# A change to a kernel

A Trainium2 kernel in Tile for eight cores. Each change is traced through the code before it is run; then its result is given, and at the end why.

## The inputs

From the reference program:

~~~python
D_MODEL = 1024
BATCH = 1
SEQ = 256
DEPTH = 2
MEM_LEN = 256
ATTN_HEADS = 8
ATTN_WIDTH = D_MODEL // 2
ATTN_HEAD_DIM = ATTN_WIDTH // ATTN_HEADS
POOL_GROUPS = 4
POOL_WIDTH = D_MODEL // 4
POOL_GROUP_DIM = POOL_WIDTH // POOL_GROUPS
POOL_WINDOWS = (2, 4, 8, 16)
CONV_GROUPS = 4
CONV_WIDTH = D_MODEL // 4
CONV_K = 3
MIX_WIDTH = ATTN_WIDTH + POOL_WIDTH + CONV_WIDTH
IN_SPLIT_WIDTHS = (ATTN_WIDTH, ATTN_WIDTH, ATTN_WIDTH, POOL_WIDTH, CONV_WIDTH, CONV_WIDTH, CONV_WIDTH)
IN_PROJ_WIDTH = sum(IN_SPLIT_WIDTHS)
DILATED_BRANCHES = ((128, 1), (512, 4), (2048, 16))
MAX_WINDOW = 2048
Q_BLOCK = 128
NEG_INF = -1e30
REL_BUCKETS = 32
REL_MAX_DIST = 128
XATTN_HEADS = 4
XATTN_HEAD_DIM = 128
XATTN_WIDTH = XATTN_HEADS * XATTN_HEAD_DIM
D_FF_DENSE = 2816
N_EXPERTS = 8
TOP_K = 2
D_FF_EXPERT = 3584
N_DENSE = (DEPTH + 1) // 2
N_MOE = DEPTH // 2
EPS = 1e-6
kernel_name = "hybrid_dilated_pool_conv_moe_trunk"
_drawn_inputs = setup_float32
def setup_float32(seed: int = 0) -> dict:
    key = jax.random.key(0)
    ks = jax.random.split(key, 24)
    f32 = jnp.float32
    def w(k, shape, fan_in):
        return jax.random.normal(k, shape, f32) * (fan_in ** -0.5)
    def gain(k, shape):
        return 1.0 + 0.02 * jax.random.normal(k, shape, f32)
    return {
        "x": jax.random.normal(ks[0], (BATCH, SEQ, D_MODEL), f32),
        "mem": jax.random.normal(ks[1], (BATCH, MEM_LEN, D_MODEL), f32),
        "rel_bias": 0.5 * jax.random.normal(ks[2], (REL_BUCKETS, ATTN_HEADS), f32),
        "mem_norm_g": gain(ks[3], (D_MODEL,)),
        "mix_norm_g": gain(ks[4], (DEPTH, D_MODEL)),
        "w_in": w(ks[5], (DEPTH, D_MODEL, IN_PROJ_WIDTH), D_MODEL),
        "conv_w": w(ks[6], (DEPTH, CONV_K, CONV_WIDTH), CONV_K),
        "pool_w": w(ks[7], (DEPTH, POOL_GROUPS, POOL_GROUP_DIM, POOL_GROUP_DIM), POOL_GROUP_DIM),
        "pool_scale": gain(ks[8], (DEPTH, POOL_WIDTH)) + 0.1 * jax.random.normal(ks[9], (DEPTH, POOL_WIDTH), f32),
        "w_out": w(ks[10], (DEPTH, MIX_WIDTH, D_MODEL), MIX_WIDTH),
        "xattn_norm_g": gain(ks[11], (DEPTH, D_MODEL)),
        "wq_x": w(ks[12], (DEPTH, D_MODEL, XATTN_WIDTH), D_MODEL),
        "wkv_x": w(ks[13], (DEPTH, D_MODEL, 2 * XATTN_WIDTH), D_MODEL),
        "wo_x": w(ks[14], (DEPTH, XATTN_WIDTH, D_MODEL), XATTN_WIDTH),
        "ffn_norm_g": gain(ks[15], (DEPTH, D_MODEL)),
        "w13_dense": w(ks[16], (N_DENSE, D_MODEL, 2 * D_FF_DENSE), D_MODEL),
        "w2_dense": w(ks[17], (N_DENSE, D_FF_DENSE, D_MODEL), D_FF_DENSE),
        "router_w": w(ks[18], (N_MOE, D_MODEL, N_EXPERTS), D_MODEL),
        "w13_moe": w(ks[19], (N_MOE, N_EXPERTS, D_MODEL, 2 * D_FF_EXPERT), D_MODEL),
        "w2_moe": w(ks[20], (N_MOE, N_EXPERTS, D_FF_EXPERT, D_MODEL), D_FF_EXPERT),
        "final_norm_g": gain(ks[21], (D_MODEL,)),
    }
def setup_float32(seed=0):
    import zlib
    import numpy as np
    out = dict(_drawn_inputs(seed))
    spreads = {}
    factors = {'mem_norm_g': 4.799, 'xattn_norm_g': 8.0, 'final_norm_g': 7.555, 'ffn_norm_g': 3.043}
    for name, (base, spread) in spreads.items():
        noise = np.random.default_rng([zlib.crc32(name.encode()), seed]).standard_normal(out[name].shape)
        drawn = base * np.exp(spread * noise) if base else spread * noise
        out[name] = __import__('jax').numpy.asarray(drawn.astype(out[name].dtype))
    for name, factor in factors.items():
        out[name] = (out[name] * factor).astype(out[name].dtype)
    return out
def setup_inputs():
    return {k: jnp.asarray(v).astype(jnp.bfloat16) for k, v in setup_float32(0).items()}
~~~

## The kernel

This version passes the check below. Parts that the changes do not touch are left out, as marked.

~~~python
import numpy as np
import concourse.bass as bass
from concourse import mybir
BF = mybir.dt.bfloat16
F16 = mybir.dt.float16
F32 = mybir.dt.float32
AF = mybir.ActivationFunctionType
OP = mybir.AluOpType
AX = mybir.AxisListType
C8 = ("core_a", "core_b", "hbm")
C4 = ("core_a", "core_b")
G8 = [list(range(8))]
def input_shard_spec():
    return {
        "x": (None, C8, None),
        "rel_bias": (None, C8),
        "conv_w": (None, None, C8),
        "pool_w": (None, C4, None, "hbm"),
        "pool_scale": (None, C8),
        "wkv_x": (None, None, C8),
        "w2_dense": (None, C8, None),
        "w13_moe": (None, C8, None, None),
        "w2_moe": (None, C8, None, None),
    }
def _consts():
# ... lines 26 to 36 left out
    A = np.zeros((4, 128, 3, 128), np.float32)
    for g, w in enumerate((2, 4, 8, 16)):
        M = np.zeros((256, 256))
# ... lines 40 to 46 left out
def kernel(tc, ins, outs):
    nc = tc.nc
    ins = {k: v[tuple(slice(None) for _ in v.shape)] for k, v in ins.items()}
# ... lines 50 to 54 left out
    beta_d = nc.dram_tensor("beta_scratch", [1, 512], F32)
    x, mem = ins["x"], ins["mem"]
    import contextlib
    st = contextlib.ExitStack()
    cpool = st.enter_context(tc.sbuf_pool(name="cst", bufs=1))
    epool = st.enter_context(tc.sbuf_pool(name="exch", bufs=1))
    work = st.enter_context(tc.sbuf_pool(name="work", bufs=1))
    work2 = st.enter_context(tc.sbuf_pool(name="work2", bufs=3))
    psy = st.enter_context(tc.psum_pool(name="psy", bufs=4))
    pss = st.enter_context(tc.psum_pool(name="pss", bufs=4))
    ring = st.enter_context(tc.sbuf_pool(name="ring", bufs=27, reuse_waits="tile"))
    def T(shape, dt, name, pool=cpool, **k):
        return pool.tile(shape, dt, name=name, **k)
    def PS(shape=(128, 512), dt=F32, name="ps"):
        return pss.tile(list(shape), dt, name=name, tag="ps")
    def PY(shape=(128, 512), dt=F32, name="py"):
        return psy.tile(list(shape), dt, name=name, tag="py")
    def R(n, name, dt=BF):
        return ring.tile([128, 2048], dt, name=name, tag="w")[:, 0:n]
    SYNC = mybir.DependencyInfo(mybir.DependencyClass.Sync, mybir.DependencyReason.DATA)
    NOSYNC = mybir.DependencyInfo(mybir.DependencyClass.NoSync, mybir.DependencyReason.DATA)
    stream, sizes = [], []
    limit = [500000]
    def wload(out, in_):
        i = nc.sync.dma_start(out=out, in_=in_)
        n = 1 if out.shape[-1] >= 256 else 2
        for d in out.shape:
            n *= d
        sizes.append(n)
        k, tot = len(stream), n
        while k > 0 and tot <= limit[0]:
            k -= 1
            tot += sizes[k]
        if tot > limit[0] and k >= 0 and k < len(stream):
            tc.add_manual_dep(i.ins, stream[k].ins.name, SYNC, reason="throttle")
        stream.append(i)
        return i
    ordered = {}
    ET = mybir.EngineType
    PINNED = (ET.PE, ET.DVE, ET.Activation, ET.SP)
    def pin():
        bb = nc.cur_bb.bb
        start = ordered.get(bb.name, (0, {}))
        prev = start[1]
        ins_ = bb.instructions
        for i in ins_[start[0]:]:
            if i.engine in PINNED:
                if i.engine in prev:
                    tc.add_manual_dep(i, prev[i.engine], NOSYNC, reason="program order")
                prev[i.engine] = i.name
        ordered[bb.name] = (len(ins_), prev)
    arf = [T([128, 8, 256], F16, f"arf{l}", epool) for l in range(2)]
    x_tok = work.tile([128, 2, 1024], F16, name="x_tok", tag="psend")[0:32, 0].bitcast(BF)
    rel = T([34, 1], BF, "rel")
    nc.vector.memset(rel[:], 1.0)
    nc.sync.dma_start(out=x_tok, in_=x[0])
    nc.sync.dma_start(out=rel[0:32], in_=ins["rel_bias"])
    oh = T([34, 512], BF, "oh")
    nc.scalar.dma_start(out=oh[:], in_=oh_d[:, :])
    grm = T([16, 128], BF, "grm")
    nc.scalar.dma_start(out=grm[:], in_=ins["mix_norm_g"].rearrange("l (j p) -> (l j) p", p=128))
    wz = T([128, 512], BF, "wz")
    nc.vector.memset(wz[:], 0.0)
    onesb = T([128, 128], BF, "onesb")
    nc.vector.memset(onesb[:], 1.0)
    eps = T([128, 1], F32, "eps")
    nc.vector.memset(eps[:], 1e-6)
    gr = T([48, 128], BF, "gr")
    gm = T([8, 128], BF, "gm")
    nc.sync.dma_start(out=gm[:], in_=ins["mem_norm_g"].rearrange("(j p) -> j p", p=128))
    cw = T([128, 2, 3], BF, "cw")
    psc = T([128, 2], BF, "psc")
    pw = T([64, 2, 32], BF, "pw")
    rw = T([128, 8, 8], BF, "rw")
    ohp = T([8, 1], F32, "ohp")
    pid = nc.sync.partition_id()
    W = {}
    wi = [ins["w_in"][l].rearrange("(j p) c -> p j c", p=128) for l in range(2)]
    def load_win(l):
        ta = R(8 * 256, "wia").rearrange("p (j c) -> p j c", j=8)
        tb = R(8 * 96, "wib").rearrange("p (j c) -> p j c", j=8)
        W["in", l] = ta, tb
        for t, o, src, n in [(ta, 0, pid * 64, 64), (ta, 64, 512 + pid * 64, 64),
                             (tb, 0, 2048 + pid * 32, 32), (tb, 32, 2304 + pid * 32, 32), (tb, 64, 1792 + pid * 32, 32),
                             (ta, 128, 1024 + pid * 64, 64), (ta, 192, 1536 + (pid // 2) * 64, 64)]:
            wload(t[:, :, o:o + n], wi[l][:, :, bass.ds(src, n)])
    def load_mix(l):
        t = R(1024, "wout")
        W["out", l] = t
        wo = ins["w_out"][l]
        wload(t[0:64], wo[bass.ds(pid * 64, 64), :])
        wload(t[64:96], wo[bass.ds(512 + pid * 32, 32), :])
        wload(t[96:128], wo[bass.ds(768 + pid * 32, 32), :])
    def load_xat(l):
        src = ins["wq_x"][l].rearrange("(j p) c -> p j c", p=128)
        W["q", l] = []
        for g in range(2):
            t = R(2048, "wq").rearrange("p (j c) -> p j c", j=4)
            W["q", l] += [t[:, j] for j in range(4)]
            for j in range(0, 4, 2):
                wload(t[:, j:j + 2], src[:, 4 * g + j:4 * g + j + 2])
        src = ins["wo_x"][l].rearrange("(j p) c -> p j c", p=128)
        W["o", l] = []
        for g in range(2):
            t = R(2048, "wo").rearrange("p (j c) -> p j c", j=2)
            W["o", l] += [t[:, j] for j in range(2)]
            for j in range(2):
                wload(t[:, j], src[:, 2 * g + j])
    def load_dense():
        wd = ins["w13_dense"][0].rearrange("(j p) c -> p j c", p=128)
        W["13"] = []
        for j in range(0, 8, 2):
            t = R(1408, "w13d").rearrange("p (j s c) -> p j s c", j=2, s=2)
            W["13"] += [t[:, 0], t[:, 1]]
            for h in range(2):
                wload(t[:, :, h], wd[:, j:j + 2, bass.ds(2816 * h + pid * 352, 352)])
        w2s = ins["w2_dense"][0]
        W["2"] = []
        for f in range(3):
            n = 128 if f < 2 else 96
            if f != 1:
                t = R(2048 if f == 0 else 1024, "w2d")
            W["2"].append(t[:, 1024 * (f == 1):1024 * (f == 1) + 1024])
            wload(W["2"][f][:n], w2s[128 * f:128 * f + n])
    NB, CAP, WX = 14, 256, 7
    wg = ins["w13_moe"][0, 0].rearrange("(j p) c -> p j c", p=128)
    w2 = ins["w2_moe"][0, 0].rearrange("(f p) c -> p f c", p=128)
    blocks = []
    extra = []
    def load_blocks(n):
        for b in range(len(blocks), min(NB, len(blocks) + n)):
            if extra and b >= 8:
                tg, tu, t2 = (extra.pop(0) for _ in range(3))
            else:
                tg, tu, t2 = R(2048, "tg"), R(2048, "tu"), R(2048, "t2")
            if b >= 5:
                limit[0] = 1500000
            tg = tg.rearrange("p (j c) -> p j c", j=8)
            tu = tu.rearrange("p (j c) -> p j c", j=8)
            t2 = t2.rearrange("p (f c) -> p f c", f=2)
            blocks.append((tg, tu, t2))
            for j in range(0, 8, 4):
                wload(tg[:, j:j + 4], wg[:, j:j + 4, 256 * b:256 * b + 256])
            for j in range(0, 8, 4):
                wload(tu[:, j:j + 4], wg[:, j:j + 4, 3584 + 256 * b:3584 + 256 * b + 256])
            for f in range(2):
                wload(t2[:, f], w2[:, 2 * b + f])
    memt = R(2048, "memt").rearrange("p (a d) -> p a d", a=2)
    ms = mem[0].rearrange("(a p) d -> p a d", p=128)
    for a in range(2):
        wload(memt[:, a], ms[:, a])
    load_win(0)
    Ap = T([128, 3, 128], F16, "Ap")
    wload(Ap[:], A_d[bass.ds(pid // 2, 1)].rearrange("o p a b -> p (o a) b"))
    wkv = R(2048, "wkv").rearrange("p (l j c) -> p l j c", l=2, j=8)
    def load_kv(l):
        src = ins["wkv_x"][l].rearrange("(j p) c -> p j c", p=128)
        for j in range(0, 8, 4):
            wload(wkv[:, l, j:j + 4], src[:, j:j + 4])
    load_kv(0)
    load_mix(0)
    load_xat(0)
    load_dense()
    load_kv(1)
    nc.sync.dma_start(out=ohp[:], in_=eye_d[:, bass.ds(pid, 1)])
    nc.sync.dma_start(out=rw[:], in_=ins["router_w"][0].rearrange("(j p) e -> p j e", p=128))
    mh = R(2048, "mh", F16).rearrange("p (j m) -> p j m", j=8)
    ml = R(2048, "ml", F16).rearrange("p (j m) -> p j m", j=8)
    id32 = T([128, 128], F32, "id32")
    nc.gpsimd.memset(id32[:], 0.0)
    nc.gpsimd.affine_select(out=id32[:], in_=id32[:], compare_op=OP.not_equal, fill=1.0, base=0,
                            pattern=[[-1, 128]], channel_multiplier=1)
    jb = T([128, 128], BF, "jb")
    nc.gpsimd.memset(jb[:], 0.0)
    nc.gpsimd.affine_select(out=jb[:], in_=jb[:], compare_op=OP.not_equal, fill=1.0, base=-127,
                            pattern=[[1, 128]], channel_multiplier=1)
    idb = T([128, 128], BF, "idb")
    nc.vector.tensor_copy(idb[:], id32[:])
    ones_d = T([128, 128], BF, "ones_d")
    nc.vector.memset(ones_d[:], 1.0 / 1024)
# ... lines 235 to 237 left out
    nc.vector.memset(ones32[:], 1.0)
    iota1 = T([128, CAP], F32, "iota1")
    nc.gpsimd.iota(iota1[:], pattern=[[1, CAP]], base=1, channel_multiplier=0, allow_small_or_imprecise_dtypes=True)
    tri = T([128, 128], BF, "tri")
    nc.gpsimd.memset(tri[:], 1.0)
    nc.gpsimd.affine_select(out=tri[:], in_=tri[:], compare_op=OP.is_gt, fill=0.0, base=0,
                            pattern=[[1, 128]], channel_multiplier=-1)
    def E(name, shape=(128, 8, 256), dt=F16):
        return T(list(shape), dt, name, epool)
# ... lines 247 to 257 left out
    incs = {}
    def send(dst, src, **kw):
        incs[id(dst)] = cc.remote_dma_broadcast_einops(dst[:], src, remote_sem=sem[id(dst)], **kw)
    def AG(dst, src):
        send(dst, src, repeat="R p f -> S p R f")
    def A2A(dst, src):
        send(dst, src, rearrange="R p S f -> S p R f")
    def recv(dst):
        cc.wait_inc(sem[id(dst)], incs[id(dst)], acquire=[dst[:]])
    LNEXP, TANH = "natural_log_exp_and_others", "exp_and_others"
    def table(name):
        nc.scalar.preload_act_table_set(name)
    nc.gpsimd.dma_start(out=gr[0:16], in_=ins["xattn_norm_g"].rearrange("l (j p) -> (l j) p", p=128))
    nc.gpsimd.dma_start(out=gr[16:32], in_=ins["ffn_norm_g"].rearrange("l (j p) -> (l j) p", p=128))
    nc.gpsimd.dma_start(out=gr[32:40], in_=ins["final_norm_g"].rearrange("(j p) -> j p", p=128))
    def tiny_loads():
        with nc.allow_non_contiguous_dma("tiny"):
            nc.gpsimd.dma_start(out=cw[96:128], in_=ins["conv_w"].rearrange("l k c -> c l k"))
            nc.gpsimd.dma_start(out=psc[64:96], in_=ins["pool_scale"].rearrange("l c -> c l"))
            nc.gpsimd.dma_start(out=pw[:], in_=ins["pool_w"].rearrange("l o c d -> c (l o) d"))
    def warm(n):
        if n:
            t = PS((128, 512), F32, "warm")
        for i in range(n):
            nc.tensor.matmul(t[:], lhsT=onesb[:], rhs=wz[:], start=True, stop=True)
    warm2 = warm
    table(LNEXP)
    warm(4)
    X = T([128, 8, 32], F32, "X")
    xps = PS((128, 8, 32), BF, "xps")
    for j in range(8):
        nc.tensor.transpose(xps[:, j], x_tok[:, 128 * j:128 * j + 128], idb[:32, :32])
    bps = PS((1, 512), F32, "bps")
    nc.tensor.matmul(bps[:], lhsT=rel[:], rhs=oh[:], start=True, stop=True)
    gps = PS((128, 64), BF, "gps")
    nc.tensor.transpose(gps[:, 0:16], grm[:], idb[:16, :16])
    nc.vector.tensor_copy(X[:], xps[:])
    G = T([128, 7, 8], F32, "G")
    class Norm:
        def __init__(self, gi, split=False):
            self.gi, self.split = gi, split
            self.sq = work.tile([128, 8, 32], BF, name="sq")
            self.xg = work.tile([128, 8, 32], F32, name="xg")
            if split:
                self.xq = work.tile([128, 8, 2, 32], BF, name="xq")
        def squares(self, h):
            k = slice(4 * h, 4 * h + 4)
            nc.scalar.activation(self.sq[:, k], X[:, k], AF.Square)
        def gains(self, h):
            k = slice(4 * h, 4 * h + 4)
            nc.vector.tensor_mul(self.xg[:, k], X[:, k], G[:, self.gi, k].unsqueeze(2).broadcast_to([128, 4, 32]))
            if self.split:
                nc.scalar.copy(self.xq[:, k, 0], self.xg[:, k])
        def low(self, h):
            if self.split:
                k = slice(4 * h, 4 * h + 4)
                nc.vector.tensor_sub(self.xq[:, k, 1], self.xg[:, k], self.xq[:, k, 0])
        def half(self, h):
            self.squares(h)
            self.gains(h)
        def root(self, col=False):
            ps = PS((128, 32), F32, "nps")
            for j in range(8):
                nc.tensor.matmul(ps[:], lhsT=ones_d[:], rhs=self.sq[:, j], start=j == 0, stop=j == 7)
            r = work.tile([128, 32], F32, name="rstd")
            nc.scalar.activation(r[:], ps[:], AF.Ln, bias=eps[:], scale=1.0)
            nc.scalar.activation(r[:], r[:], AF.Exp, scale=-0.5)
            self.r = r
            if col:
                return self.column()
            return r
        def column(self):
            ps = PS((32, 1), F32, "ncol")
            for j in range(8):
                nc.tensor.matmul(ps[:], lhsT=self.sq[:, j], rhs=ones_d[:, 0:1], start=j == 0, stop=j == 7)
            c = work.tile([32, 1], F32, name="rcol")
            nc.scalar.activation(c[:], ps[:], AF.Ln, bias=eps[:32], scale=1.0)
            nc.scalar.activation(c[:], c[:], AF.Exp, scale=-0.5)
            return c
        def apply(self, hi, col=False):
            c = self.root(col)
            nc.vector.tensor_mul(hi, self.xg[:], self.r[:].unsqueeze(1).broadcast_to([128, 8, 32]))
            return c
    def copy_out(o, ps, q):
        i = ps[:].rearrange("p j (s t) -> p j s t", s=8)
        if q % 2:
            nc.scalar.copy(o[:, 2 * q:2 * q + 2], i)
        else:
            nc.vector.tensor_copy(o[:, 2 * q:2 * q + 2], i)
    def partial_out(mm, nf):
        snd = work.tile([128, 8, 256], F16, name="psend", tag="psend")
        o = snd[:].rearrange("p s (j t) -> p j s t", j=8)
        pss_ = [PY((128, 2, 256), F32, "part") for _ in range(4)]
        for f in range(nf):
            for q in range(4):
                for j in range(2):
                    mm(2 * q + j, f, pss_[q][:, j], dict(start=f == 0 and j == 0, stop=f == nf - 1 and j == 1))
        for q in range(4):
            copy_out(o, pss_[q], q)
        return snd
    def reduce_in(dst, nrm):
        recv(dst)
        for h in range(2):
            ps = PS((128, 128), F32, "rsum")
            for r in range(8):
                nc.tensor.matmul(ps[:], lhsT=idh[:], rhs=dst[:, r, 128 * h:128 * h + 128], start=r == 0, stop=r == 7)
            nc.vector.tensor_add(X[:, 4 * h:4 * h + 4], X[:, 4 * h:4 * h + 4], ps[:].rearrange("p (j t) -> p j t", j=4))
            nrm.squares(h)
        for h in range(2):
            nrm.gains(h)
    def softmax_rows(ps, P, segs, name, filler=None):
        n = len(segs)
        mx = work.tile([128, n], F32, name=name + "mx")
        sm = work.tile([128, n], F32, name=name + "sm")
        for i, (a, b) in enumerate(segs):
            nc.vector.reduce_max(mx[:, i:i + 1], ps[:, a:b], axis=AX.X, negate=True)
        for i, (a, b) in enumerate(segs):
            nc.scalar.activation(P[:, a:b], ps[:, a:b], AF.Exp, bias=mx[:, i:i + 1], scale=1.0, accum_out=sm[:, i:i + 1])
        if filler:
            filler()
        nc.vector.reciprocal(sm[:], sm[:])
        for i, (a, b) in enumerate(segs):
            nc.vector.tensor_scalar(P[:, a:b], P[:, a:b], sm[:, i:i + 1], None, OP.mult)
    psc32 = T([128, 2], F32, "psc32")
    cw32 = T([128, 2, 3], F32, "cw32")
    Bh = T([128, 384], BF, "Bh")
    Bl = T([128, 384], BF, "Bl")
    B32 = T([128, 384], F32, "B32")
    Gm = T([128, 8], F32, "Gm")
    mr = T([128, 256], F32, "mr")
    def bias_row():
        brow = arf[0][:].rearrange("p a f -> p (a f)")[0:1, 0:1024].bitcast(F32)
        nc.vector.tensor_copy(brow, bps[:])
        nc.gpsimd.dma_start(out=beta_d[:, :], in_=brow)
    def bias_load():
        bt = beta_d[:, :].tensor
        nc.gpsimd.dma_start(out=B32[:, 0:128], in_=bass.AP(bt, 128, [[1, 128], [1, 128]]))
        nc.gpsimd.dma_start(out=B32[:, 128:384], in_=bass.AP(bt, 0, [[1, 128], [1, 256]]))
        tiny_loads()
    def bias_split():
        nc.vector.tensor_copy(Bh[:], B32[:])
        nc.vector.tensor_sub(Bl[:], B32[:], Bh[:])
    def mem_stats():
        msq = arf[0][:].rearrange("p a f -> p (a f)")[:, 1024:2048].bitcast(BF)
        ssq = T([128, 2], F32, "ssq")
        for a in range(2):
            nc.scalar.activation(msq, memt[:, a], AF.Square, accum_out=ssq[:, a:a + 1])
        nc.scalar.activation(ssq[:], ssq[:], AF.Ln, bias=eps[:], scale=1.0 / 1024)
        nc.scalar.activation(ssq[:], ssq[:], AF.Exp, scale=-0.5)
        return ssq
    def mem_split(js, dve=()):
        ts = {j: PY((128, 2, 256), BF, "mps") for j in js if j % 2 == 0}
        for j in js:
            for a in range(2):
                nc.tensor.transpose(ts[j & 6][:, j % 2, 128 * a:128 * a + 128], memt[:, a, 128 * j:128 * j + 128], idb[:])
        for j in js:
            if j in dve:
                nc.vector.tensor_scalar(mh[:, j], ts[j & 6][:, j % 2], Gm[:, j:j + 1], None, OP.mult)
            else:
                nc.scalar.activation(mh[:, j], ts[j & 6][:, j % 2], AF.Copy, scale=Gm[:, j:j + 1])
            if j % 2:
                for i in (j - 1, j):
                    nc.vector.scalar_tensor_tensor(ml[:, i], ts[j - 1][:, i % 2], Gm[:, i:i + 1], mh[:, i], OP.mult, OP.subtract)
    def mem_rstd(ssq):
        mps = PS((128, 256), F32, "mps2")
        for a in range(2):
            dg = work2.tile([128, 128], F32, name="dg")
            nc.vector.tensor_scalar(dg[:], id32[:], ssq[:, a:a + 1], None, OP.mult)
            nc.tensor.matmul(mps[:, 128 * a:128 * a + 128], lhsT=ones32[:], rhs=dg[:], start=True, stop=True)
        nc.scalar.copy(mr[:], mps[:])
    kps = {}
    def kv_mm(l):
        kp = PY((128, 256), F32, "kp")
        kps[l] = kp
        for j in range(8):
            nc.tensor.matmul(kp[:], lhsT=wkv[:, l, j], rhs=mh[:, j], start=j == 0, stop=False)
            nc.tensor.matmul(kp[:], lhsT=wkv[:, l, j], rhs=ml[:, j], start=False, stop=j == 7)
    def kv_send(l):
        sk = work.tile([128, 2, 256], F16, name="sk")
        k32 = work.tile([128, 256], F32, name="k32", tag="k32")
        nc.vector.tensor_mul(k32[:], kps[l][:], mr[:])
        nc.scalar.copy(sk[:, 0], k32[:])
        nc.vector.tensor_sub(sk[:, 1], k32[:], sk[:, 0])
        AG(akv[l], sk[:].rearrange("p h m -> p (h m)"))
    V = {}
    def vtrans(l):
        av = akv[l][:].rearrange("p r (h m) -> p r h m", h=2)
        vt = T([128, 2, 4, 128], F16, f"v{l}")
        V[l] = vt
        for a in range(2):
            ps = PY((128, 4, 128), F16, "vps")
            for h in range(4):
                nc.tensor.transpose(ps[:, h], av[:, 4 + h, 0, 128 * a:128 * a + 128], idh[:])
            nc.scalar.copy(vt[:, a], ps[:])
    def mixer_send(l, nrm):
        xn = work.tile([128, 8, 32], F16, name="xn")
        nrm.apply(xn[:])
        AG(axn[l], xn[:].rearrange("p j t -> p (j t)"))
    def mixer(l, bg_end):
        xa = axn[l][:].rearrange("p r (j t) -> p r j t", j=8)
        wa, wb = W["in", l]
        warm(6 if l else 0)
        recv(axn[l])
        q16 = work.tile([64, 256], F16, name="q16")
        k16 = work.tile([64, 256], F16, name="k16")
        for a in range(2):
# ... lines 464 to 466 left out
            if a == 0:
                nc.vector.tensor_scalar(q16[:, 0:128], qk[0:64], 0.125, None, OP.mult)
                nc.vector.tensor_copy(k16[:, 0:128], qk[64:128])
            else:
                nc.scalar.activation(q16[:, 128:256], qk[0:64], AF.Copy, scale=0.125)
                nc.scalar.copy(k16[:, 128:256], qk[64:128])
        cb = PS((96, 256), F32, "cb")
        for j in range(8):
            nc.tensor.matmul(cb[:], lhsT=wb[:, j], rhs=xa[:, :, j], start=j == 0, stop=j == 7)
        if l == 0:
# ... lines 477 to 479 left out
            nc.vector.tensor_copy(cw32[96:128], cw[96:128])
        lg = PY((128, 384), F32, "lg")
        nc.tensor.matmul(lg[:], lhsT=jb[:], rhs=Bh[:], start=True, stop=False)
        nc.tensor.matmul(lg[:], lhsT=jb[:], rhs=Bl[:], start=False, stop=False)
        nc.tensor.matmul(lg[:, 0:128], lhsT=q16[:, 0:128], rhs=k16[:, 0:128], start=False, stop=False)
        nc.tensor.matmul(lg[:, 128:384], lhsT=q16[:, 128:256], rhs=k16[:], start=False, stop=True)
        cS = work.tile([128, 256], F32, name="cS")
        hS = work.tile([128, 256], F32, name="hS")
        bS = work.tile([128, 256], F32, name="bS")
# ... lines 489 to 491 left out
        up = work.tile([128, 258], F32, name="up")
# ... lines 493 to 501 left out
        P = work.tile([128, 384], F16, name="P")
        v16 = work.tile([128, 2, 64], F16, name="v16")
        uh = work.tile([128, 2, 64], F16, name="uh")
        ul = work.tile([128, 2, 64], F16, name="ul")
        mx = work.tile([128, 2], F32, name="atmx")
        sm = work.tile([128, 2], F32, name="atsm")
        yc = work.tile([128, 256], F32, name="yc")
# ... lines 509 to 521 left out
        yt = work.tile([128, 256], F16, name="yt")
# ... lines 523 to 530 left out
        ph = work.tile([64, 256], F16, name="ph")
        pl = work.tile([64, 256], F16, name="pl")
        nc.scalar.copy(ph[:], pp[:])
        nc.vector.tensor_sub(pl[:], pp[:], ph[:])
        PT = work.tile([128, 384], F16, name="PT")
# ... lines 536 to 557 left out
        nrm = Norm(2 + l, split=True)
        reduce_in(arw[l], nrm)
        return nrm
    def xattn(l, nrm, nxt):
# ... lines 562 to 574 left out
        q32 = work.tile([128, 4, 32], F32, name="q32")
        nc.vector.scalar_tensor_tensor(q32[:], ps[:], 128 ** -0.5, r[:].unsqueeze(1).broadcast_to([128, 4, 32]), OP.mult, OP.mult)
        qh = work.tile([128, 4, 32], F16, name="qh")
        ql = work.tile([128, 4, 32], F16, name="ql")
# ... lines 579 to 587 left out
        P = work.tile([128, 256], F16, name="xP")
# ... lines 589 to 595 left out
        PT = work.tile([128, 2, 128], F16, name="xPT")
# ... lines 597 to 602 left out
        o16 = work.tile([128, 4, 32], F16, name="o16")
        nc.vector.tensor_copy(o16[:], op[:])
        for g in range(2):
# ... lines 606 to 611 left out
            nxt.half(g)
    def swiglu_tile(gu, h_out, tmp):
        nc.scalar.activation(tmp, gu[0], AF.Tanh, scale=0.5)
        nc.vector.scalar_tensor_tensor(tmp, tmp, 1.0, gu[0], OP.add, OP.mult)
        nc.vector.scalar_tensor_tensor(h_out, tmp, 0.5, gu[1], OP.mult, OP.mult)
    def dense_ffn(bg, nrm):
        hn = work.tile([128, 8, 32], F16, name="hn")
# ... lines 619 to 625 left out
        H = work.tile([128, 3, 256], F16, name="Hd")
        for f in range(3):
# ... lines 628 to 633 left out
            tmp = work2.tile([128, 256], F32, name="sgt")
            swiglu_tile((gu[:n, 0], gu[:n, 1]), H[:n, f], tmp[:n])
        def mm(j, f, o, fl):
            n = 128 if f < 2 else 96
            nc.tensor.matmul(o, lhsT=W["2"][f][:n, 128 * j:128 * j + 128], rhs=H[:n, f], **fl)
# ... lines 639 to 642 left out
        nrm = Norm(1)
        reduce_in(arf[0], nrm)
        return nrm
    def moe(nrm):
        hn = work.tile([128, 8, 32], F16, name="hn")
        rcol = nrm.apply(hn[:], col=True)
# ... lines 649 to 674 left out
        hT = work.tile([128, 2, 1024], F16, name="hT", tag="psend")
# ... lines 676 to 686 left out
        gus = [PS((128, 2, CAP), F32, "gu") for _ in range(3)]
# ... lines 688 to 690 left out
        agf = agt[:].rearrange("e r t -> e (r t)")
        gc = PY((128, 2), F32, "gc")
        for a in range(2):
            nc.tensor.matmul(gc[:, a:a + 1], lhsT=agf[:, 128 * a:128 * a + 128], rhs=ohp[:], start=a == 0, stop=a == 1)
        mk = T([128, 2], BF, "mk")
        nc.vector.tensor_scalar(mk[:], gc[:], 0.0, None, OP.is_gt)
        gcol = T([128, 2], F16, "gcol")
        nc.scalar.copy(gcol[:], gc[:])
        pp = PY((128, 2), F32, "pos")
        nc.tensor.matmul(pp[:], lhsT=tri[:], rhs=mk[:], start=True, stop=False)
        nc.tensor.matmul(pp[:, 1:2], lhsT=onesb[:], rhs=mk[:, 0:1], start=False, stop=True)
        pm = T([128, 2], F32, "pm")
        nc.vector.scalar_tensor_tensor(pm[:], pp[:], 1.0, mk[:], OP.add, OP.mult)
        cps = PY((1, 1), F32, "cps")
        for a in range(2):
            nc.tensor.matmul(cps[:], lhsT=mk[:, a:a + 1], rhs=onesb[:, 0:1], start=a == 0, stop=a == 1)
        cnt_i = T([1, 1], mybir.dt.int32, "cnt_i")
        nc.vector.tensor_scalar(cnt_i[:], cps[:], 1.0, None, OP.max)
        Sg = arw[1][:, 0:2].bitcast(BF)
        hg = axn[0][:].bitcast(BF)
        for a in range(2):
            nc.vector.tensor_scalar(Sg[:, a], iota1[:], pm[:, a:a + 1], None, OP.is_equal)
        cnt2_f = T([1, 1], F32, "cnt2_f")
        nc.vector.tensor_scalar(cnt2_f[:], cps[:], 128.5, 255.0, OP.is_gt, OP.mult)
        cnt2_i = T([1, 1], mybir.dt.int32, "cnt2_i")
        nc.vector.tensor_scalar(cnt2_i[:], cnt2_f[:], 1.0, None, OP.add)
        cnt4_i = T([1, 1], mybir.dt.int32, "cnt4_i")
        nc.vector.tensor_scalar(cnt4_i[:], cnt2_f[:], 511.0 / 255.0, 1.0, OP.mult, OP.add)
        cnt = nc.tensor.value_load(cnt_i[:], min_val=1, max_val=256)
        sr, sr2 = nc.tensor.shape_register(0), nc.tensor.shape_register(1)
        nc.tensor.move_shape([sr], [[(1, cnt)]])
        srs = []
        for eng in (nc.vector, nc.scalar):
            c = eng.value_load(cnt_i[:], min_val=1, max_val=256)
            srs.append(eng.shape_register(0))
            eng.move_shape([srs[-1]], [[(CAP, 2), (1, c)]])
        def cols_copy(q, out, in_):
            r = srs[q % 2]
            out, in_ = out.shape_from_register(r), in_.shape_from_register(r)
            if q % 2:
                nc.scalar.activation(out, in_, AF.Copy)
            else:
                nc.vector.tensor_copy(out, in_)
        for h in range(4):
            ps = PY((128, 2, CAP), F32, "hgp")
            for j in range(2):
                for a in range(2):
                    nc.tensor.matmul(ps[:, j].shape_from_register(sr), lhsT=hT[:, a, 256 * h + 128 * j:256 * h + 128 * j + 128],
                                     rhs=Sg[:, a].shape_from_register(sr), start=j == 0 and a == 0, stop=j == 1 and a == 1)
            cols_copy(h, hg[:, 2 * h:2 * h + 2], ps[:])
        c4 = nc.tensor.value_load(cnt4_i[:], min_val=1, max_val=512)
        nc.tensor.move_shape([sr2], [[(1, c4)]])
        def scatter_matrix():
            ps = PS((128, 512 + 8), BF, "swp")
            for c in range(2):
                for a in range(2):
                    nc.tensor.transpose(ps[:, 256 * c + 128 * a:256 * c + 128 * a + 128], Sg[:, a, 128 * c:128 * c + 128], idb[:])
            nc.scalar.copy(Sc, ps[:, 0:512].rearrange("p (c t) -> p c t", c=2))
            ps = PS((128, 2), F32, "gsp")
            for c in range(2):
                for a in range(2):
                    nc.tensor.matmul(ps[:, c:c + 1], lhsT=Sg[:, a, 128 * c:128 * c + 128], rhs=gcol[:, a:a + 1], start=a == 0, stop=a == 1)
            nc.scalar.copy(gslot[:], ps[:])
        Sc = arw[1][:, 4:6].bitcast(BF)
        gslot = T([128, 2], F32, "gslot")
        pend = []
        def down():
            b, f, H = pend.pop(0)
            last = b == NB - 1 and f == 1
            for h in range(2):
                nc.tensor.matmul(acc[0][h][:], lhsT=H[:, 0:128], rhs=blocks[b][2][:, f, 512 * h:512 * h + 512],
                                 start=False, stop=last)
            for h in range(2):
                nc.tensor.matmul(acc[1][h][:].shape_from_register(sr2), lhsT=H[:, 128:256],
                                 rhs=blocks[b][2][:, f, 512 * h:512 * h + 512].shape_from_register(sr2), start=False, stop=last)
            if f == 1:
                pin()
                load_blocks(1)
        for b in range(NB):
            tg, tu, t2 = blocks[b]
            for f in range(2):
                gu = gus[(2 * b + f) % 3]
                for s, t in enumerate((tg, tu)):
                    for j in range(8):
                        nc.tensor.matmul(gu[:, s].shape_from_register(sr), lhsT=t[:, j, 128 * f:128 * f + 128],
                                         rhs=hg[:, j].shape_from_register(sr), start=j == 0, stop=j == 7)
                if b == 0 and f == 1:
                    acc = [[PY((128, 512), F32, f"acc{c}{h}") for h in range(2)] for c in range(2)]
                    for t in acc[0] + acc[1]:
                        nc.tensor.matmul(t[:], lhsT=onesb[:], rhs=wz[:], start=True, stop=False)
                tmp = work2.tile([128, 256], F32, name="sgt")
                H = work2.tile([128, CAP], BF, name="Hm")
                swiglu_tile((gu[:, 0], gu[:, 1]), H[:], tmp[:])
                if len(pend) == 2:
                    down()
                if b == 2 and f == 0:
                    scatter_matrix()
                pend.append((b, f, H))
        warm2(2)
        down()
        warm2(1)
        down()
        c2 = nc.tensor.value_load(cnt2_i[:], min_val=1, max_val=256)
        sr3 = nc.tensor.shape_register(2)
        nc.tensor.move_shape([sr3], [[(1, c2)]])
        wide = []
        for eng in (nc.vector, nc.scalar):
            c = eng.value_load(cnt2_i[:], min_val=1, max_val=256)
            wide.append(eng.shape_register(2))
            eng.move_shape([wide[-1]], [[(1, c)]])
        Yh = axn[1][:].rearrange("p (c a) f -> p c (a f)", c=2)
        for c in range(2):
            for q in range(2):
                for h in range(2):
                    o, i = Yh[:, c, 512 * h + 256 * q:512 * h + 256 * q + 256], acc[c][h][:, 256 * q:256 * q + 256]
                    if c:
                        o, i = o.shape_from_register(wide[h]), i.shape_from_register(wide[h])
                    if h:
                        nc.scalar.activation(o, i, AF.Copy, scale=gslot[:, c:c + 1])
                    else:
                        nc.vector.tensor_scalar(o, i, gslot[:, c:c + 1], None, OP.mult)
        snd = arw[0]
        so = snd[:].rearrange("p s (j t) -> p j s t", j=8)
        for q in (0, 2, 1, 3):
            ps = PS((128, 2, 256), F32, "part")
            for j in range(2):
                k = slice(256 * q + 128 * j, 256 * q + 128 * j + 128)
                nc.tensor.matmul(ps[:, j], lhsT=Yh[:, 0, k], rhs=Sc[:, 0], start=j == 0, stop=False)
                nc.tensor.matmul(ps[:, j].shape_from_register(sr3), lhsT=Yh[:, 1, k], rhs=Sc[:, 1].shape_from_register(sr3),
                                 start=False, stop=j == 1)
            i = ps[:].rearrange("p j (s t) -> p j s t", s=8)
            (nc.scalar.copy if q in (2, 3) else nc.vector.tensor_copy)(so[:, 2 * q:2 * q + 2], i)
        A2A(arf[1], snd[:])
        table(LNEXP)
        warm(WX)
        nrm = Norm(6)
        reduce_in(arf[1], nrm)
        return nrm
    nc.vector.tensor_copy(G[:, 0:2], gps[:, 0:16].rearrange("p (n j) -> p n j", j=8))
    bias_row()
    nrm = Norm(0)
    for h in range(2):
        nrm.half(h)
    mixer_send(0, nrm)
    bias_load()
    gmps = PS((128, 64), BF, "gmps")
    nc.tensor.transpose(gmps[:, 0:8], gm[:], idb[:8, :8])
    nc.vector.tensor_copy(Gm[:], gmps[:, 0:8])
    mem_split(range(6), dve=(4, 5))
    ssq = mem_stats()
    warm(5)
    pin()
    def mixer_end():
        grps = PS((128, 64), BF, "grps")
        nc.tensor.transpose(grps[:, 8:48], gr[0:40], idb[:40, :40])
        nc.vector.tensor_copy(G[:, 2:7], grps[:, 8:48].rearrange("p (n j) -> p n j", j=8))
        mem_split((6, 7))
        kv_mm(0)
        kv_send(0)
    nrm = mixer(0, mixer_end)
    pin()
    nxt = Norm(4)
    xattn(0, nrm, nxt)
    pin()
    rw32 = T([128, 8, 8], F32, "rw32")
    def bg_dense():
        kv_mm(1)
        kv_send(1)
        nc.vector.tensor_copy(rw32[:], rw[:])
    load_win(1)
    load_mix(1)
    load_xat(1)
    nrm = dense_ffn(bg_dense, nxt)
    pin()
    load_blocks(6)
    mixer_send(1, nrm)
    nrm = mixer(1, lambda: None)
    pin()
    load_blocks(1)
    nxt = Norm(5)
    xattn(1, nrm, nxt)
    pin()
    fl = lambda t: t.rearrange("p a f -> p (a f)").bitcast(BF)
    extra += [fl(ahn[0][:]), fl(arf[0][:]), fl(akv[0][:, 0:4])]
    load_blocks(3)
    nrm = moe(nxt)
    fn = work.tile([128, 8, 32], BF, name="fn")
    nrm.apply(fn[:])
    fo = work.tile([128, 1024], BF, name="msq2", tag="msq2")[0:32]
    for q in range(4):
        fp = PS((32, 256), BF, "fps")
        for j in range(2):
            nc.tensor.transpose(fp[:, 128 * j:128 * j + 128], fn[:, 2 * q + j], idb[:])
        (nc.scalar.copy if q % 2 else nc.vector.tensor_copy)(fo[:, 256 * q:256 * q + 256], fp[:])
        AG(afin[q], fo[:, 256 * q:256 * q + 256])
    for q in range(4):
        recv(afin[q])
        eng = nc.scalar if q % 2 else nc.sync
        eng.dma_start(out=outs[0][0].rearrange("(r p) f -> p r f", r=8)[:, :, 256 * q:256 * q + 256], in_=afin[q])
    pin()
    st.close()
~~~

## The check

Each version is built for the chip and then run in the instruction-level simulator with its race detector on. The run must end, and the outputs must be finite and agree with the reference within bounds. A version can fail by a data race, a semaphore race, a deadlock, NaN or inf, wrong values, a read of memory that it has not written, or a refusal by the build. The simulator fills memory that was never written with NaN and refuses most reads of bytes that still belong to an earlier tile. Tile gives a tile its slot at its first write; tiles of one tag take their slots in the order in which the code first writes them, while other ready work may be reordered; a deadlock over slots is found when the kernel is built.

## Change 1, to the kernel above

~~~diff
--- before.py
+++ after.py
@@ -120,15 +120,19 @@
     eps = T([128, 1], F32, "eps")
     nc.vector.memset(eps[:], 1e-6)
     gr = T([48, 128], BF, "gr")
-    gm = T([8, 128], BF, "gm")
-    nc.sync.dma_start(out=gm[:], in_=ins["mem_norm_g"].rearrange("(j p) -> j p", p=128))
+    gm = T([128, 8], BF, "gm")
+    nc.sync.dma_start(out=gm[:], in_=ins["mem_norm_g"].rearrange("(p j) -> p j", j=8))
     cw = T([128, 2, 3], BF, "cw")
     psc = T([128, 2], BF, "psc")
     pw = T([64, 2, 32], BF, "pw")
-    rw = T([128, 8, 8], BF, "rw")
+    rw = work.tile([128, 1024], BF, name="rw", tag="msq2")[0:8].rearrange("j (p e) -> j p e", e=8)
     ohp = T([8, 1], F32, "ohp")
+    W = {}
+    memt = R(2048, "memt").rearrange("p (a d) -> p a d", a=2)
+    ms = mem[0].rearrange("(a p) d -> p a d", p=128)
+    for a in range(2):
+        wload(memt[:, a], ms[:, a])
     pid = nc.sync.partition_id()
-    W = {}
     wi = [ins["w_in"][l].rearrange("(j p) c -> p j c", p=128) for l in range(2)]
     def load_win(l):
         ta = R(8 * 256, "wia").rearrange("p (j c) -> p j c", j=8)
@@ -199,25 +203,19 @@
                 wload(tu[:, j:j + 4], wg[:, j:j + 4, 3584 + 256 * b:3584 + 256 * b + 256])
             for f in range(2):
                 wload(t2[:, f], w2[:, 2 * b + f])
-    memt = R(2048, "memt").rearrange("p (a d) -> p a d", a=2)
-    ms = mem[0].rearrange("(a p) d -> p a d", p=128)
-    for a in range(2):
-        wload(memt[:, a], ms[:, a])
     load_win(0)
     Ap = T([128, 3, 128], F16, "Ap")
     wload(Ap[:], A_d[bass.ds(pid // 2, 1)].rearrange("o p a b -> p (o a) b"))
     wkv = R(2048, "wkv").rearrange("p (l j c) -> p l j c", l=2, j=8)
     def load_kv(l):
-        src = ins["wkv_x"][l].rearrange("(j p) c -> p j c", p=128)
-        for j in range(0, 8, 4):
-            wload(wkv[:, l, j:j + 4], src[:, j:j + 4])
+        wload(wkv[:, l].rearrange("p j c -> p (j c)"), ins["wkv_x"][l].rearrange("(p j) c -> p (j c)", j=8))
     load_kv(0)
     load_mix(0)
     load_xat(0)
     load_dense()
     load_kv(1)
     nc.sync.dma_start(out=ohp[:], in_=eye_d[:, bass.ds(pid, 1)])
-    nc.sync.dma_start(out=rw[:], in_=ins["router_w"][0].rearrange("(j p) e -> p j e", p=128))
+    nc.sync.dma_start(out=rw.rearrange("j p e -> j (p e)"), in_=ins["router_w"][0].rearrange("(j p) e -> j (p e)", p=128))
     mh = R(2048, "mh", F16).rearrange("p (j m) -> p j m", j=8)
     ml = R(2048, "ml", F16).rearrange("p (j m) -> p j m", j=8)
     id32 = T([128, 128], F32, "id32")
@@ -294,10 +292,10 @@
     nc.vector.tensor_copy(X[:], xps[:])
     G = T([128, 7, 8], F32, "G")
     class Norm:
-        def __init__(self, gi, split=False):
+        def __init__(self, gi, split=False, half=False):
             self.gi, self.split = gi, split
             self.sq = work.tile([128, 8, 32], BF, name="sq")
-            self.xg = work.tile([128, 8, 32], F32, name="xg")
+            self.xg = work.tile([128, 8, 32], BF if half else F32, name="xh" if half else "xg")
             if split:
                 self.xq = work.tile([128, 8, 2, 32], BF, name="xq")
         def squares(self, h):
@@ -406,10 +404,11 @@
         nc.scalar.activation(ssq[:], ssq[:], AF.Exp, scale=-0.5)
         return ssq
     def mem_split(js, dve=()):
+        mt = memt.rearrange("p a (d j) -> p a j d", j=8)
         ts = {j: PY((128, 2, 256), BF, "mps") for j in js if j % 2 == 0}
         for j in js:
             for a in range(2):
-                nc.tensor.transpose(ts[j & 6][:, j % 2, 128 * a:128 * a + 128], memt[:, a, 128 * j:128 * j + 128], idb[:])
+                nc.tensor.transpose(ts[j & 6][:, j % 2, 128 * a:128 * a + 128], mt[:, a, j], idb[:])
         for j in js:
             if j in dve:
                 nc.vector.tensor_scalar(mh[:, j], ts[j & 6][:, j % 2], Gm[:, j:j + 1], None, OP.mult)
@@ -757,17 +756,19 @@
         def down():
             b, f, H = pend.pop(0)
             last = b == NB - 1 and f == 1
-            for h in range(2):
-                nc.tensor.matmul(acc[0][h][:], lhsT=H[:, 0:128], rhs=blocks[b][2][:, f, 512 * h:512 * h + 512],
-                                 start=False, stop=last)
-            for h in range(2):
-                nc.tensor.matmul(acc[1][h][:].shape_from_register(sr2), lhsT=H[:, 128:256],
-                                 rhs=blocks[b][2][:, f, 512 * h:512 * h + 512].shape_from_register(sr2), start=False, stop=last)
+            for c in (1, 0):
+                for h in range(2):
+                    o, i = acc[c][h][:], blocks[b][2][:, f, 512 * h:512 * h + 512]
+                    if c:
+                        o, i = o.shape_from_register(sr2), i.shape_from_register(sr2)
+                    nc.tensor.matmul(o, lhsT=H[:, 128 * c:128 * c + 128], rhs=i, start=False, stop=last)
             if f == 1:
                 pin()
                 load_blocks(1)
         for b in range(NB):
             tg, tu, t2 = blocks[b]
+            if b == NB - 1:
+                break
             for f in range(2):
                 gu = gus[(2 * b + f) % 3]
                 for s, t in enumerate((tg, tu)):
@@ -786,9 +787,24 @@
                 if b == 2 and f == 0:
                     scatter_matrix()
                 pend.append((b, f, H))
-        warm2(2)
+        b = NB - 1
         down()
-        warm2(1)
+        for s, t in enumerate((tg, tu)):
+            for i in range(2):
+                for f in range(2):
+                    for j in range(4 * i, 4 * i + 4):
+                        nc.tensor.matmul(gus[(2 * b + f) % 3][:, s].shape_from_register(sr), lhsT=t[:, j, 128 * f:128 * f + 128],
+                                         rhs=hg[:, j].shape_from_register(sr), start=j == 0, stop=j == 7)
+                if s == 1 and i == 0:
+                    down()
+        for f in range(2):
+            gu = gus[(2 * b + f) % 3]
+            tmp = work2.tile([128, 256], F32, name="sgt")
+            H = work2.tile([128, CAP], BF, name="Hm")
+            swiglu_tile((gu[:, 0], gu[:, 1]), H[:], tmp[:])
+            pend.append((b, f, H))
+        warm2(4)
+        down()
         down()
         c2 = nc.tensor.value_load(cnt2_i[:], min_val=1, max_val=256)
         sr3 = nc.tensor.shape_register(2)
@@ -799,7 +815,7 @@
             wide.append(eng.shape_register(2))
             eng.move_shape([wide[-1]], [[(1, c)]])
         Yh = axn[1][:].rearrange("p (c a) f -> p c (a f)", c=2)
-        for c in range(2):
+        for c in (1, 0):
             for q in range(2):
                 for h in range(2):
                     o, i = Yh[:, c, 512 * h + 256 * q:512 * h + 256 * q + 256], acc[c][h][:, 256 * q:256 * q + 256]
@@ -822,8 +838,8 @@
             (nc.scalar.copy if q in (2, 3) else nc.vector.tensor_copy)(so[:, 2 * q:2 * q + 2], i)
         A2A(arf[1], snd[:])
         table(LNEXP)
-        warm(WX)
-        nrm = Norm(6)
+        warm(11)
+        nrm = Norm(6, half=True)
         reduce_in(arf[1], nrm)
         return nrm
     nc.vector.tensor_copy(G[:, 0:2], gps[:, 0:16].rearrange("p (n j) -> p n j", j=8))
@@ -833,9 +849,7 @@
         nrm.half(h)
     mixer_send(0, nrm)
     bias_load()
-    gmps = PS((128, 64), BF, "gmps")
-    nc.tensor.transpose(gmps[:, 0:8], gm[:], idb[:8, :8])
-    nc.vector.tensor_copy(Gm[:], gmps[:, 0:8])
+    nc.vector.tensor_copy(Gm[:], gm[:])
     mem_split(range(6), dve=(4, 5))
     ssq = mem_stats()
     warm(5)
@@ -856,7 +870,10 @@
     def bg_dense():
         kv_mm(1)
         kv_send(1)
-        nc.vector.tensor_copy(rw32[:], rw[:])
+        rps = PS((128, 8, 8), BF, "rps")
+        for e in range(8):
+            nc.tensor.transpose(rps[:, e], rw[:, :, e], idb[:8, :8])
+        nc.vector.tensor_copy(rw32[:], rps[:].rearrange("p e j -> p j e"))
     load_win(1)
     load_mix(1)
     load_xat(1)
@@ -874,14 +891,19 @@
     extra += [fl(ahn[0][:]), fl(arf[0][:]), fl(akv[0][:, 0:4])]
     load_blocks(3)
     nrm = moe(nxt)
-    fn = work.tile([128, 8, 32], BF, name="fn")
-    nrm.apply(fn[:])
     fo = work.tile([128, 1024], BF, name="msq2", tag="msq2")[0:32]
+    fps = []
     for q in range(4):
-        fp = PS((32, 256), BF, "fps")
+        fp = (PS if q % 2 else PY)((32, 256), BF, "fps")
+        fps.append(fp)
         for j in range(2):
-            nc.tensor.transpose(fp[:, 128 * j:128 * j + 128], fn[:, 2 * q + j], idb[:])
-        (nc.scalar.copy if q % 2 else nc.vector.tensor_copy)(fo[:, 256 * q:256 * q + 256], fp[:])
+            nc.tensor.transpose(fp[:, 128 * j:128 * j + 128], nrm.xg[:, 2 * q + j], idb[:])
+    rcol = nrm.column()
+    for q in range(4):
+        if q % 2:
+            nc.scalar.activation(fo[:, 256 * q:256 * q + 256], fps[q][:], AF.Copy, scale=rcol[:])
+        else:
+            nc.vector.tensor_scalar(fo[:, 256 * q:256 * q + 256], fps[q][:], rcol[:], None, OP.mult)
         AG(afin[q], fo[:, 256 * q:256 * q + 256])
     for q in range(4):
         recv(afin[q])
~~~

### Trace

1. The diff, hunk by hunk.
 - `gm` becomes [128, 8], loaded with `(p j) -> p j`.
 - `rw` becomes eight partitions of a `work` tile with tag `msq2`.
 - `W` and the `memt` loads move ahead of `pid`.
 - `load_kv` becomes one DMA with row order `(p j)`. The `rw` DMA becomes `j (p e)`.
 - `Norm` gains `half`, which gives a BF `xg` under tag `xh`.
 - `mem_split` transposes `mt[:, a, j]`, which has step 8.
 - `down` runs `c` in (1, 0).
 - Block 13 leaves the loop, and its matmuls are split into half contractions.
 - The `warm` counts change. `Yh` is copied with c=1 first.
 - `Norm(6, half=True)` is used at the end.
 - `gmps` goes, and `Gm` is copied from `gm`.
 - `bg_dense` adds eight transposes into `rps`.
 - The tail transposes the unscaled `xg` into four `fps` tiles and scales by `rcol`.

2. Memory-side indices. Does every operand of the kv contraction use one order of d?
 - `memt.rearrange("p a (d j) -> p a j d", j=8)` at j picks element 8d+j, so after the transpose partition p of `mh[:, j]` holds feature 8p+j.
 - `gm[p, j]` is `mem_norm_g[8p+j]`.
 - `wkv[p, l, j]` is row 8p+j, by `(p j) c -> p (j c)`.
 - At p=0, j=0 all three name 0. At p=5, j=3 they name 43. At p=127, j=7 they name 1023.
 - `ml` is built from the same transposes and the same `Gm`. `mem_stats` sums over all 1024 features, so order does not matter there.
 - The weights of both layers come through `load_kv`. The three agree.

3. The kv DMA shape. `wkv[:, l]` is [128, 8, 128], flattened to 1024 adjacent elements. The source shard is [1024, 128], and eight consecutive rows make 1024 contiguous elements if the shard is stored as its own tensor, which `input_shard_spec` suggests. Source and destination counts match. In `wload` the last dim is 1024, so `n` counts 131072 once; this only feeds the throttle.

4. Moved loads. Does `memt` now take a different ring slot?
 - Between the old place and the new one there are only function definitions and `blocks`/`extra` lists; no `R` call runs there.
 - `load_win(0)` still follows. `memt` stays the first ring tile, and the throttle's stream order is unchanged.
 - `W = {}` precedes `load_win`, and `pid` is still assigned before its first use. Closed.

5. `Gm`. The removed block was one PSUM tile, one transpose and one copy. The new `nc.vector.tensor_copy(Gm[:], gm[:])` has [128, 8] on both sides and reads bytes the DMA wrote in full. It keeps its place before `mem_split`, and Tile supplies the wait on the DMA.

6. Router weights. Who writes the bytes read by the transposes?
 - The DMA fills rows 0..7 with 1024 elements each: row j, column 8p+e is `router_w[128j+p, e]`.
 - `rw[:, :, e]` is [8, 128], and its transpose against `idb[:8, :8]` gives `rps[p, e, j]`.
 - The copy with `p e j -> p j e` yields `rw32[p, j, e]` = `router_w[128j+p, e]`, the old layout.
 - Each transpose writes eight BF elements at byte 16e: even count, 4-byte start. The Trainium skill's PSUM page says such pairs land at their own addresses, and that a transpose overwrites rather than accumulates, so clearing the bank's bits between transposes is harmless.
 - The eight outputs are read by VectorE in one copy after the last; Tile serializes same-bank users on two engines.

7. Slot of `rw`. Tag `msq2` with `bufs=1` is now shared by `rw` and the final `fo`, both [128, 1024] BF. Does `fo` wait on something that waits on it? `rw`'s last readers are the eight transposes in `bg_dense`, long before `fo` is written, so it is released. No other printed line uses the tag; dense_ffn and the other omitted parts are not seen. `rps` needs one of four `pss` slots and is freed by a copy that follows at once. How many are open where `bg` is called is in the omitted part of dense_ffn.

8. `down` order. For c=1 the operands are `acc[1][h]` and `i`, both shaped by `sr2`, with `H[:, 128:256]`; for c=0 neither is shaped and `H[:, 0:128]` is used. Those are the old four matmuls in a new order, on four separate `psy` banks. All use `start=False` after the `wz` matmul with `start=True`, so no bank's bits are cleared in between.

9. The last block by hand.
 - Trip (1,0) pops (0,0); trip (1,1) pops (0,1) and loads block 10; trip (4,1) loads block 13. At the `break`, `tg, tu` are block 13, which exists.
 - After b=12, `pend` is [(12,0), (12,1)]. The first `down()` pops (12,0).
 - Then s=0, i=0 gives f=0 j=0..3, f=1 j=0..3; i=1 gives j=4..7 for both; then s=1, with (12,1) popped after its first half.
 - (12,1) calls `load_blocks(1)`, whose range is empty at 14 blocks.
 - Afterwards both swiglus append (13,0) and (13,1), and the two last `down()` calls drain `pend`; `last` is true only for (13,1).

10. Do the interleaved groups spoil each other's bits? f=0 uses `gus[26 % 3]` = `gus[2]`, f=1 uses `gus[0]`: two banks. Within one bank, s=0 reaches j=7 before s=1 issues j=0 with `start=True`. That clear removes bits, not data, and s=0 gets no later matmul. The `down` in the middle writes `acc` banks. The groups hold.

11. Reuse in block 13. `gus[2]` was last read for (11,1) and `gus[0]` for (12,0); both swiglus come earlier in program order. `Hm` has three slots: H(11,1) was consumed in the loop, H(12,0) and H(12,1) by the downs that precede the new swiglus. Four `warm` matmuls take one `ps` tile beside at most three `gus` tiles: at most 4 of 4, with no other tile of that tag open. No cycle.

12. `Yh` with c=1 first. `wide[h]` is set by `move_shape` on the same engine just above, and the final `pin()` keeps printed order on DVE and Activation. `acc[1]` is finished before `acc[0]`'s last matmuls, and these are different banks, so the read can run beside those writes. `gslot` was written at b=2. Each half is still written before the `part` matmuls read it.

13. The tail norm. `Norm(6, half=True)` writes `xg` as BF in `gains`, X times gain. Parameter `half` is never stored on `self`, so the method `half` survives. `xh` and the dropped `fn` are both 512 bytes.
 - The transposes are BF in, BF out, with `idb`; each `fps` is [32, 256].
 - PY holds q=0 and 2 after the four `acc` tiles are read; PS holds q=1, q=3 and `ncol`: 3 of 4.

14. The scale. `column()` gives [32, 1] from `sq` times 1/1024, then Ln with eps and Exp at -0.5, after `table(LNEXP)`. The per-token value multiplies row t, which is the partition of `fps`, so scaling after the transpose equals scaling before. Both consumers take a [32, 1] F32 pointer starting at partition 0 and one PSUM input, a legal BF read. `rcol` reuses moe's earlier slot, last read inside moe. Is the precision lost? A BF rounding of `xg` and one of the output, instead of one: relative error of about 2^-8 at worst, no cancellation between.

15. The four sends still use disjoint columns of `fo` and their own `afin[q]` and semaphore, and the `recv` lines are unchanged. No new semaphore pairing appears.

16. Weighing. No step ended in a fault. The riskiest new access is the split of block 13's accumulation groups, closed by `gus[(2 * b + f) % 3]` keeping the two f groups in separate banks with s outermost. What remains is unseen: the tag `msq2` and the open `ps` tiles in the omitted lines, plus one extra rounding in the output. The forecast is a pass.

Verdict before the run: it passes the check (chance of passing: 87 in 100).

### Result

The version passed the check.

## Why change 1 passed

A near version was refused by the build:

~~~text
ValueError: Not enough space for pool "ring" with 108 kb per partition, max_allocated=0 in MemoryType.SB. There was 107.8125 kb per partition left
Pool allocated at kernel.py:75
~~~

From that version to this one:

~~~diff
--- before.py
+++ after.py
@@ -126,5 +126,5 @@
     psc = T([128, 2], BF, "psc")
     pw = T([64, 2, 32], BF, "pw")
-    rw = T([8, 128, 8], BF, "rw")
+    rw = work.tile([128, 1024], BF, name="rw", tag="msq2")[0:8].rearrange("j (p e) -> j p e", e=8)
     ohp = T([8, 1], F32, "ohp")
     W = {}
@@ -216,5 +216,5 @@
     load_kv(1)
     nc.sync.dma_start(out=ohp[:], in_=eye_d[:, bass.ds(pid, 1)])
-    nc.sync.dma_start(out=rw[:].rearrange("j p e -> j (p e)"), in_=ins["router_w"][0].rearrange("(j p) e -> j (p e)", p=128))
+    nc.sync.dma_start(out=rw.rearrange("j p e -> j (p e)"), in_=ins["router_w"][0].rearrange("(j p) e -> j (p e)", p=128))
     mh = R(2048, "mh", F16).rearrange("p (j m) -> p j m", j=8)
     ml = R(2048, "ml", F16).rearrange("p (j m) -> p j m", j=8)
~~~

The change was most easily broken by SBUF space, at the router weights. The message gives the rule: pool "ring" needs 108 kb per partition and 107.8125 kb were left, a shortage of 0.1875 kb, or 192 bytes. 27 slots of 2048 BF elements are 27 × 4 KiB = 108 KiB, the size that the message names.

In the near version `rw = T([8, 128, 8], BF, "rw")` takes 128 × 8 × 2 = 2048 bytes in `cst`, though only eight partitions are used; the kernel before the change held 64 × 2 = 128 bytes there. This version's line `rw = work.tile([128, 1024], BF, name="rw", tag="msq2")[0:8]...` puts the same 2048 bytes in the slot that `fo` of tag `msq2` needs anyway, so `rw` adds nothing. The 2048 bytes it no longer takes in `cst` exceed the 192 that were missing.

Sharing is sound because `rw`'s last printed readers are the transposes `nc.tensor.transpose(rps[:, e], rw[:, :, e], idb[:8, :8])`, and `fo` is first written after `moe(nxt)`. The layout also holds: `rw[j, p, e]` is row 128j+p, and `p e j -> p j e` restores the old `rw32`.

The feature order 8p+j in `memt`, `gm` and `wkv` agrees as well, and block 13's two interleaved groups stay in separate `gus` banks.

On a chip. No chip run of this version is shown, and a pass in the simulator leaves that open.

The trace in hindsight. The forecast was right. Step 7 comes nearest: it sees `rw` and `fo` share `msq2` and closes the wait, but never asks what that sharing saves. Step 13 compares two 512-byte tiles, and no step adds up the space that is left for ring. Steps 2, 6, 9 and 10 close the value risks correctly. Step 11's "4 of 4" holds as an upper bound, since `gus[1]` was last read for (12,1): the four `warm` matmuls are those of `warm2(4)`, after which no `ps` tile is taken until `part`. Step 4's "only function definitions and `blocks`/`extra` lists" is false as worded, since `pid`, `wi`, `wg`, `w2` and the constants `NB, CAP, WX` are set there too; its conclusion holds, as none of these calls `R`. Step 14's "about 2^-8 at worst" is the bound of one BF rounding; two can add up to about 2^-7. Step 7 rested on left-out dense_ffn lines for open `ps` tiles; the pass settles that, other uses of `msq2`, and step 14's extra rounding.

To carry over. When a load is re-laid onto few partitions, count its free-dimension bytes, since they are reserved on all partitions, and check them against the slack of the last pool; if it borrows a tag's slot, check that its last reader precedes the next tile's first write.
